# Two-layer mixer and product-key expert network with adaptive normalisation

A Trainium2 kernel in Tile, and a series of changes to it. Each change is traced through the code, then its result is given.

Each of two layers runs `mixer` (attention, pooling and convolution branches, then an output projection) and `peer` (product-key top-16 selection, then a sum over 128 chunks of experts). Weights stream through `prep_raw`, `prep_hi` and `prep_lo`: a DMA into a `wr` tile (5 slots), a rounded high part by ScalarE into `wh` (3 slots), and the remainder by VectorE or GpSimd into `wl` (3 slots). The lists `raws`, `half` and `ready` carry these tiles in first-in, first-out order, and `mm` adds three TensorE products per column into a PSUM bank. Tile derives the semaphores from the tile accesses, and a tile's slot is free again once its last reader is done. `peer` fills the time of its one-hot loop with `do_A` chunks whose results wait in the DRAM tile `Sd`; from index `AHEAD` on, `do_A` results wait in `gelu_q`.

## The inputs

The reference program's inputs, by name, type and shape:

~~~text
x: float32 [1, 512, 1024]
c: float32 [1, 1024]
positions: int32 [1, 512]
norm1_g: float32 [2, 1024]
norm2_g: float32 [2, 1024]
w_ada: float32 [2, 1024, 6144]
b_ada: float32 [2, 6144]
w_in: float32 [2, 1024, 1792]
q_norm_g: float32 [2, 64]
k_norm_g: float32 [2, 64]
attn_sink: float32 [2, 8]
conv_w: float32 [2, 3, 256]
pool_w: float32 [2, 4, 64, 64]
pool_scale: float32 [2, 256]
w_out: float32 [2, 1024, 1024]
peer_wq: float32 [2, 1024, 2048]
peer_keys: float32 [2, 2, 128, 128]
peer_u: float32 [2, 16384, 1024]
peer_v: float32 [2, 16384, 1024]
~~~

## The kernel

This version passes the check below. Parts that the changes do not touch are left out, as marked.

~~~python
import math
from contextlib import ExitStack
import numpy as np
import concourse.bass as bass
import concourse.tile as tile
from concourse import mybir
from concourse.masks import make_identity
F32 = mybir.dt.float32
F32R = mybir.dt.float32r
F16 = mybir.dt.float16
BF16 = mybir.dt.bfloat16
I32 = mybir.dt.int32
U32 = mybir.dt.uint32
AF = mybir.ActivationFunctionType
ALU = mybir.AluOpType
AX = mybir.AxisListType
PSUM = bass.MemoryType.PSUM
DRAM = bass.MemoryType.DRAM
P = 128
D = 1024
NC = 8
S = 512
DEPTH = 2
NH = 8
NKEY = 128
TOPK = 16
NPAIR = NH * TOPK
DT = 384
NIN = 14
NCHUNK = 128
EPS = 1e-6
MASKV = -1e30
THETA = 500000.0
GSC = 16384.0
AHEAD = 44
TB = 32
IG = 4
WR = 5
POOL_WINDOWS = (2, 4, 8, 16)
C_SELA = 0
C_ROT = C_SELA + 5 * 32
C_ICNT = C_ROT + 128
C_SELB = C_ICNT + 1024
C_MIX = C_SELB + 5 * 128
C_MASK = C_MIX
C_INVF = C_MASK + 384
C_END = C_INVF + 1
# ... lines 48 to 72 left out
class Build:
    def __init__(self, ctx, tc, A, out, depth=DEPTH, dbg=None):
# ... lines 75 to 82 left out
        self.cp = ctx.enter_context(tc.tile_pool(name="cp", bufs=1))
        self.wp = ctx.enter_context(tc.tile_pool(name="wp", bufs=2))
        self.psA = ctx.enter_context(tc.tile_pool(name="psA", bufs=2, space=PSUM))
        self.dp = ctx.enter_context(tc.tile_pool(name="dramp", bufs=1, space=DRAM))
    def n(self, s):
        self.uid += 1
        return f"{s}_{self.uid}"
    def bankA(self):
        return self.psA.tile([P, 512], F32, tag="A", name=self.n("pa"))
    def bank(self, pool, tag, bufs):
        return pool.tile([P, 512], F32, tag=tag, name=self.n("pb"), bufs=bufs)
    def tap(self, key, ap):
        if key in self.dbg:
            self.nc.sync.dma_start(self.dbg[key], ap)
    def setup(self):
        nc, cp, A = self.nc, self.cp, self.A
        t = lambda shape, dt, nm: cp.tile(shape, dt, name=nm, tag=nm)
# ... lines 100 to 137 left out
        dg = self.wp.tile([P, NC, P], F32, tag="wr", name="dg", bufs=WR)
# ... lines 139 to 145 left out
    def setup2(self, tp):
        nc, cp, A = self.nc, self.cp, self.A
        t = lambda shape, dt, nm: cp.tile(shape, dt, name=nm, tag=nm)
# ... lines 149 to 151 left out
        self.trig = self.dp.tile([2, P, S], F32, name="trig", tag="trig")
        tmp = lambda nm, w=S, dt=F32: tp.tile([P, w], dt, tag=nm, name=self.n(nm), bufs=1)
# ... lines 154 to 189 left out
    def ada_load(self, l, part, c, w=None):
        if c == 0:
            self.modp[l, part] = self.cp.tile([P, NC], F32, name=f"mod{l}_{part}", tag=f"mod{l}_{part}")
        if w is None:
            w = self.wp.tile([P, D], F32, tag="wr", name=self.n("adaw"), bufs=WR)
        self.nc.sync.dma_start(w, self.A["w_ada"][l, part * NC + c])
        return w
    def ada_col(self, l, part, c, w=None, pool=False):
        nc = self.nc
        if w is None:
            w = self.ada_load(l, part, c)
        if pool:
            nc.gpsimd.tensor_tensor(w, w, self.cact, ALU.mult)
            return
        nc.vector.scalar_tensor_tensor(w, w, 1.0, self.cact, ALU.mult, ALU.mult,
                                       accum_out=self.modp[l, part][:, c:c + 1])
    def ada_fix(self, l, part, c0, c1):
        nc = self.nc
        m = self.modp[l, part][:, c0:c1]
        b = self.par["b_ada", l][:, part * NC + c0:part * NC + c1]
        nc.vector.tensor_tensor(m, m, b, ALU.add)
        if part in (1, 4):
            g = self.par["norm1" if part == 1 else "norm2", l][:, c0:c1]
            nc.vector.scalar_tensor_tensor(m, m, 1.0, g, ALU.add, ALU.mult)
    def ada(self, l, first=0):
        for part in range(first, 6):
            for c in range(NC):
                self.ada_col(l, part, c)
                if c == NC - 1:
                    self.ada_fix(l, part, 0, NC)
                    self.ready_parts.add((l, part))
                yield
    def stream_init(self, items):
        self.items = items
        self.pos = 0
        self.ready = []
        self.half = []
        self.raws = []
    def prep_raw(self):
        if self.pos < len(self.items):
            raw = self.wp.tile([P, D], F32, tag="wr", name=self.n("wr"), bufs=WR)
            self.nc.sync.dma_start(raw, self.items[self.pos])
            self.pos += 1
            self.raws.append(raw)
    def prep_hi(self, hi=None):
        if not self.raws:
            self.prep_raw()
        if not self.raws:
            return
        raw = self.raws.pop(0)
        if hi is None:
            hi = self.wp.tile([P, D], F32R, tag="wh", name=self.n("wh"), bufs=3)
        self.nc.scalar.copy(hi, raw)
        self.half.append((raw, hi))
    def prep_lo(self, eng=None, lo=None):
        if not self.half:
            return
        raw, hi = self.half.pop(0)
        if lo is None:
            lo = self.wp.tile([P, D], F32R, tag="wl", name=self.n("wl"), bufs=3)
        (eng or self.nc.vector).tensor_tensor(lo, raw, hi.bitcast(F32), ALU.subtract)
        self.ready.append((hi, lo))
    def prep(self, eng=None):
        while len(self.half) + len(self.ready) < 2 and (self.raws or self.pos < len(self.items)):
            self.prep_hi()
        if not self.ready:
            self.prep_lo(eng)
    def take(self, eng=None):
        self.prep(eng)
        return self.ready.pop(0)
    def mm(self, ps, w, hh, hl, width, cs, first, last):
        nc = self.nc
        hi, lo = w
        for c in cs:
            wh = hi[:, c * P:(c + 1) * P]
            wl = lo[:, c * P:(c + 1) * P]
            nc.tensor.matmul(ps[:, :width], wh, hh[c][:, :width], start=c == first, stop=False)
            nc.tensor.matmul(ps[:, :width], wh, hl[c][:, :width], start=False, stop=False)
            nc.tensor.matmul(ps[:, :width], wl, hh[c][:, :width], start=False, stop=c == last)
    def chunk(self, ps, hh, hl, width, eng=None):
        w = self.take(eng)
        self.prep_hi()
        self.prep_lo(eng)
        self.mm(ps, w, hh, hl, width, range(NC), 0, NC - 1)
    def chunk_multi(self, pss, hh, hl, step, eng=None, spare=None):
        n = len(pss)
        while len(self.half) + len(self.ready) < n:
            self.prep_hi()
        while len(self.ready) < n:
            self.prep_lo(eng)
        ws = [self.ready.pop(0) for _ in range(n)]
        for c in range(NC):
# ... lines 282 to 284 left out
            if c == (3 if n < 3 else 5):
                hi, lo = spare or (None, None)
                self.prep_hi(hi)
                self.prep_lo(eng, lo)
    def tables(self):
        self.nc.scalar.preload_act_table_set("natural_log_exp_and_others")
    def rsqrt(self, alloc, ms, rows, out, eps=False):
        nc = self.nc
        a, r = alloc()[:rows], out[:rows]
        t = ms
        cut = [slice(0, S // 2), slice(S // 2, S)]
        if eps:
            t = alloc()[:rows]
            nc.vector.tensor_scalar(t, ms, EPS, None, ALU.add)
        for h in cut:
            nc.scalar.activation(a[:, h], t[:, h], AF.Ln)
        for h in cut:
            nc.scalar.activation(r[:, h], a[:, h], AF.Exp, scale=-0.5)
        for h in cut:
            nc.vector.tensor_tensor(a[:, h], r[:, h], r[:, h], ALU.mult)
        for h in cut:
            nc.vector.scalar_tensor_tensor(a[:, h], a[:, h], -0.5, t[:, h], ALU.mult, ALU.mult)
        for h in cut:
            nc.vector.scalar_tensor_tensor(r[:, h], a[:, h], 1.5, r[:, h], ALU.add, ALU.mult)
        return r
    def norm_eps(self, sq):
        self.nc.vector.tensor_scalar(sq, sq, EPS * NC, None, ALU.add)
    def norm_sum(self, ms, sq, first, last):
        self.nc.tensor.matmul(ms, self.onesD, sq, start=first, stop=last)
    def warm(self, ps, n):
        for _ in range(n):
            self.nc.tensor.matmul(ps, self.iota, self.iota4.rearrange("p a b -> p (a b)"), start=True, stop=True)
    def norm_apply(self, alloc, x, l, which):
# ... lines 318 to 320 left out
        def low(c, tmp):
            nc.vector.scalar_tensor_tensor(hl[:, c], tmp, sh[:, c:c + 1], hh[:, c].bitcast(F32),
                                           ALU.add, ALU.subtract)
        prev = None
        for c in range(NC):
# ... lines 326 to 334 left out
    def mixer(self, l, ada):
        nc, tc, A, x = self.nc, self.tc, self.A, self.x
        hh, hl, hc, lc = self.hh, self.hl, self.hc, self.lc
        with tc.tile_pool(name=f"mix{l}", bufs=1) as mp, \
                tc.tile_pool(name=f"mixps{l}", bufs=4, space=PSUM) as psm:
            bankB = lambda: self.bank(psm, "B", 4)
            bankC = lambda: self.bank(psm, "C", 1)
            bankE = lambda: self.bank(psm, "E", 1)
            t = lambda shape, dt, nm, **k: mp.tile(shape, dt, tag=nm, name=self.n(nm), **k)
            tmp_ = lambda: t([P, S], F32, "tmp", bufs=4)
            ch = t([P, 4, S], F32R, "ch")
            cl = t([P, 4, S], F32R, "cl")
# ... lines 347 to 366 left out
            def loads():
# ... lines 368 to 377 left out
                for gi in range(4):
                    o = (gi % 2) * 64
                    ld.dma_start(pw[o:o + 64, gi // 2, o:o + 64], A["pool_w"][l, gi])
            pre = lambda k: None
            ap1 = self.norm_apply(tmp_, x, l, 1)
            spare = None
            if l == 0:
                flat = lambda a: a.rearrange("p a b -> p (a b)")
                prs = [flat(t([P, 4, 384], F32, "pr", bufs=3))[:, 0:D] for _ in range(3)]
                ch_, qk_ = flat(ch), flat(qk)
                slots = [qk_[:, 0:D], qk_[:, D:2 * D], *prs, flat(trig), cst[:, 0:D]]
                slot = lambda k: slots[k if k < 7 else (k - 7) % 6]
                spare = (ch_[:, 0:D], ch_[:, D:2 * D])
                loaded, used = [0], [0]
                def col_load():
                    k = loaded[0]
                    if k < 2 * NC:
                        loaded[0] += 1
                        self.ada_load(0, k % 2, k // 2, slot(k))
                def col_use():
                    k = used[0]
                    if k < 2 * NC:
                        used[0] += 1
                        self.ada_col(0, k % 2, k // 2, slot(k), k % 2 == 0)
                def fix(c):
                    w = slot(2 * c)
                    nc.scalar.activation(w, w, AF.Copy, accum_out=self.modp[0, 0][:, c:c + 1])
                    for part in range(2):
                        self.ada_fix(0, part, c, c + 1)
                    while loaded[0] < 2 * NC and loaded[0] - (7 if loaded[0] < 13 else 6) <= 2 * c + 1:
                        col_load()
                for k in range(7):
# ... lines 410 to 413 left out
                for c in range(0, NC, 2):
# ... lines 415 to 420 left out
                    self.norm_sum(ms, sq[0], c == 0, c == NC - 2)
                self.tables()
                for k in range(4):
                    col_use()
                self.prep_hi()
                self.prep_lo(nc.gpsimd)
                for c in range(2):
                    fix(c)
                self.rsqrt(tmp_, ms, P, self.rn)
                for k in range(2):
                    self.prep_hi()
                    self.prep_lo(nc.gpsimd)
                for k in range(2):
                    col_use()
# ... lines 435 to 449 left out
            else:
                for k in range(2):
                    self.prep_raw()
                loads()
                step = lambda c: next(ap1, None)
            bg = self.stepper(ada)
            msq = bankC()
            sqs = {}
            def qk_raw(i, ps):
                sqs[i] = tmp_()
                if i % 2:
                    nc.scalar.activation(sqs[i], ps, AF.Square)
                nc.vector.tensor_copy(qk[:, i], ps)
                if i % 2 == 0:
                    nc.scalar.activation(sqs[i], ps, AF.Square)
            def qk_ms(i):
                nc.tensor.matmul(msq[:32], self.selA[:, i], sqs[i], start=i == 0, stop=i == 4)
# ... lines 467 to 470 left out
            for i in range(n0):
                qk_raw(i, pss[i])
            self.prep_hi()
            pre(1)
            todo = list(range(n0))
            for i in range(n0, 5):
                ps = self.bankA()
                self.chunk(ps, hc, lc, S, nc.gpsimd)
                for k in todo:
                    qk_ms(k)
                todo = [i]
                qk_raw(i, ps)
                pre(2)
                bg(2)
            self.tables()
            ps = self.bankA()
            self.chunk(ps, hc, lc, S, nc.gpsimd)
            qk_ms(4)
            nc.scalar.copy(vT, ps)
            gsel = t([32, 5, P], F32, "gsel")
            nc.vector.tensor_tensor(gsel[:, 0], self.selB[:, 0], qkg[:, 0], ALU.mult)
            nc.vector.tensor_tensor(gsel[:, 1:5], self.selB[:, 1:5],
                                    qkg[:, 1:2].broadcast_to([32, 4, P]), ALU.mult)
            r = self.rsqrt(tmp_, msq[:32], 32, t([P, S], F32, "rqk"), True)
            pre(9)
            self.tables()
            def pool_in(c):
                ps = self.bankA()
                self.chunk(ps, hc, lc, S, None if c else nc.gpsimd)
                u = t([P, S + 16], F32, "pu", bufs=2)
                nc.gpsimd.memset(u, 0.0)
                nc.scalar.copy(u[:, 8:8 + S], ps)
                s2 = t([P, S + 16], F32, "ps2", bufs=1)
                s4 = t([P, S + 16], F32, "ps4", bufs=1)
                g = nc.gpsimd
                g.tensor_tensor(s2[:, 1:528], u[:, 0:527], u[:, 1:528], ALU.add)
                g.tensor_tensor(s4[:, 2:527], s2[:, 1:526], s2[:, 3:528], ALU.add)
                dst = t([P, S], F32, "pm", bufs=2)
                if c == 0:
                    g.tensor_tensor(dst[0:64], s2[0:64, 8:520], self.icnt[0:64, 0], ALU.mult)
                    g.tensor_tensor(dst[64:128], s4[64:128, 8:520], self.icnt[64:128, 0], ALU.mult)
                else:
                    s8 = t([P, S + 16], F32, "ps2", bufs=1)
                    s16 = t([P, S + 16], F32, "ps4", bufs=1)
                    g.tensor_tensor(s8[:, 4:525], s4[:, 2:523], s4[:, 6:527], ALU.add)
                    g.tensor_tensor(s16[64:128, 8:520], s8[64:128, 4:516], s8[64:128, 12:524], ALU.add)
                    g.tensor_tensor(dst[0:64], s8[0:64, 8:520], self.icnt[0:64, 1], ALU.mult)
                    g.tensor_tensor(dst[64:128], s16[64:128, 8:520], self.icnt[64:128, 1], ALU.mult)
                g.tensor_tensor(dst, dst, u[:, 8:520], ALU.subtract)
                return dst
            def pool_out(c, dst):
                ps = bankB()
                nc.tensor.matmul(ps, pw[:, c], dst, start=True, stop=True)
                nc.scalar.activation(ch[:, 2 + c], ps, AF.Copy, scale=psc[:, c:c + 1])
                nc.vector.scalar_tensor_tensor(cl[:, 2 + c], ps, psc[:, c:c + 1], ch[:, 2 + c].bitcast(F32),
                                               ALU.mult, ALU.subtract)
            def qk_norm(i):
                b = bankB()
                nc.tensor.matmul(b, gsel[:, i], r, start=True, stop=True)
                nc.vector.tensor_tensor(qk[:, i], qk[:, i], b, ALU.mult)
            def qk_rope(i):
                b = bankB()
                nc.tensor.matmul(b, self.rot, qk[:, i], start=True, stop=True)
                tmp = tmp_()
                nc.vector.tensor_tensor(tmp, b, self.sinT, ALU.mult)
                (nc.gpsimd if i > 1 else nc.vector).tensor_tensor(qk[:, i], qk[:, i], self.cosT, ALU.mult)
                nc.vector.tensor_tensor(qk[:, i], qk[:, i], tmp, ALU.add)
            us, convs = [], []
            def conv_gate(c):
                ps = self.bankA()
                self.chunk(ps, hc, lc, S)
                cc = t([P, S + 2], F32, "cc", bufs=2)
                nc.vector.memset(cc[:, 0:1], 0.0)
                nc.vector.memset(cc[:, S + 1:S + 2], 0.0)
                nc.scalar.copy(cc[:, 1:S + 1], ps)
                us.append(cc)
            def conv_mid(c):
                ps = self.bankA()
                self.chunk(ps, hc, lc, S)
                u = us[c]
                nc.vector.tensor_tensor(u[:, 1:S + 1], ps, u[:, 1:S + 1], ALU.mult)
                y = t([P, S], F32, "cy", bufs=2)
                nc.vector.tensor_scalar(y, u[:, 1:S + 1], convw[:, c, 1:2], None, ALU.mult)
                nc.vector.scalar_tensor_tensor(y, u[:, 0:S], convw[:, c, 0:1], y, ALU.mult, ALU.add)
                nc.vector.scalar_tensor_tensor(y, u[:, 2:S + 2], convw[:, c, 2:3], y, ALU.mult, ALU.add)
                convs.append(y)
            def conv_out(c):
                ps = self.bankA()
                self.chunk(ps, hc, lc, S)
                conv_end(c, ps)
            def conv_end(c, ps):
                y = convs[c]
                nc.vector.tensor_tensor(y, y, ps, ALU.mult)
                nc.scalar.copy(ch[:, c], y)
                nc.vector.tensor_tensor(cl[:, c], y, ch[:, c].bitcast(F32), ALU.subtract)
            pm0 = pool_in(0)
            bg(2)
# ... lines 568 to 595 left out
            def span(n_):
                k0, k1 = max(n_ - 1, 0), min(n_ + 2, 4)
                return k0, k1, (k1 - k0) * P
            def att_scores(n_, g):
                k0, k1, w = span(n_)
# ... lines 601 to 617 left out
                es = t([P, 4], F32, "es", bufs=3)
                nc.vector.tensor_tensor(es, sk, nm, ALU.subtract)
                nc.vector.tensor_scalar(nm, nm, -1.0, None, ALU.mult)
                sm = t([P, 4], F32, "sm", bufs=3)
# ... lines 622 to 625 left out
                nc.scalar.activation(es, es, AF.Exp)
                return pr, sm, es
            def att_norm(n_, pr, sm, es):
                w = span(n_)[2]
                nc.vector.tensor_tensor(sm, sm, es, ALU.add)
                nc.vector.reciprocal(sm, sm)
                for j in range(4):
                    if j < 2:
                        nc.vector.tensor_scalar(pr[:, j, :w], pr[:, j, :w], sm[:, j:j + 1], None, ALU.mult)
                    else:
                        nc.scalar.activation(pr[:, j, :w], pr[:, j, :w], AF.Copy, scale=sm[:, j:j + 1])
            def att_turn(n_, g, pr):
                pts = []
                for kb in range(span(n_)[2] // P):
                    b = bankE() if kb == 1 else self.bankA()
                    for j in range(4):
                        nc.tensor.transpose(b[:, j * P:(j + 1) * P], pr[:, j, kb * P:(kb + 1) * P], self.ident)
                    pt = t([P, 512], F32, "pt", bufs=3)
                    (nc.scalar.copy if kb == 1 else nc.vector.tensor_copy)(pt, b)
                    pts.append(pt)
                return pts
            def att_out(n_, g, pts, av):
                k0, pb = span(n_)[0], g * 64
                for kb, pt in enumerate(pts):
                    nc.tensor.matmul(av[pb:pb + 64], v[:, k0 + kb, pb:pb + 64], pt,
                                     start=kb == 0, stop=kb == len(pts) - 1)
            order = [(n_, g) for n_ in range(4) for g in range(2)]
            ps1, w1 = self.bankA(), self.take()
            self.prep_hi()
            self.prep_lo()
            self.mm(ps1, w1, hc, lc, S, range(4), 0, NC - 1)
            att = {0: att_scores(*order[0])}
# ... lines 658 to 662 left out
            cat_l = lc[0:4] + [cl[:, c] for c in range(4)]
            av, wo, pso, late = None, [], [], None
            for idx, (n_, g) in enumerate(order):
                pts = att_turn(n_, g, att.pop(idx)[0])
                if late:
                    late()
                    late = None
                if idx < 7:
                    att_norm(order[idx + 1][0], *att[idx + 1])
                if idx < 6:
                    att[idx + 2] = att_scores(*order[idx + 2])
                else:
                    wo.append(self.take(nc.gpsimd))
                    pso.append(self.bankA() if idx == 6 else bankB())
                    self.mm(pso[-1], wo[-1], cat_h, cat_l, S, range(4, 8), 4, -1)
                if g == 0:
                    av = bankC()
                att_out(n_, g, pts, av)
                bg(1)
                if g == 1:
                    dst = hh[:, 0:4, n_ * P:(n_ + 1) * P]
                    av4 = av.rearrange("p (a b) -> p a b", a=4)
                    def late(dst=dst, av4=av4, n_=n_):
                        nc.vector.tensor_copy(dst, av4)
                        nc.vector.tensor_tensor(hl[:, 0:4, n_ * P:(n_ + 1) * P], av4, dst.bitcast(F32),
                                                ALU.subtract)
            late()
            g1 = self.modp[l, 2]
            ms = bankC()
            for c in range(NC):
                if c < 2:
                    ps = pso[c]
                    if c == 0:
                        self.prep_lo(nc.gpsimd)
                    self.mm(ps, wo[c], cat_h, cat_l, S, range(4), 4, 3)
                    if c == 0:
                        self.prep_hi()
                else:
                    ps = self.bankA()
                    self.chunk(ps, cat_h, cat_l, S, nc.gpsimd)
                nc.vector.scalar_tensor_tensor(x[:, c], ps, g1[:, c:c + 1], x[:, c], ALU.mult, ALU.add)
                if c == NC - 1:
                    self.tables()
                sq = t([P, S], F32, "rqk") if c == 0 else tmp_()
                nc.scalar.activation(sq, x[:, c], AF.Square)
                if c == 0:
                    sqsum = sq
                    self.norm_eps(sq)
                elif c < NC - 1:
                    nc.gpsimd.tensor_tensor(sqsum, sqsum, sq, ALU.add)
                bg(1)
            self.norm_sum(ms, sqsum, True, False)
            self.norm_sum(ms, sq, False, True)
            self.warm(bankE(), 20)
            self.rsqrt(tmp_, ms, P, self.rn)
            while (l, 4) not in self.ready_parts:
                next(ada)
            self.tap(f"xm{l}", x)
    def peer(self, l, bg, bg2):
        nc, tc, A, x = self.nc, self.tc, self.A, self.x
        hh, hl, hc, lc = self.hh, self.hl, self.hc, self.lc
        Gd = self.dp.tile([DT // TB, P, NCHUNK, TB], F32, name=f"Gd{l}", tag="Gd")
        pss = [self.bankA(), self.bankA()]
        with tc.tile_pool(name=f"nrm{l}", bufs=1) as npool:
            alloc = lambda: npool.tile([P, S], F32, tag="tmp", name=self.n("tmp"), bufs=4)
            ap2 = self.norm_apply(alloc, x, l, 2)
            self.chunk_multi(pss, hc, lc, lambda c: next(ap2), nc.gpsimd)
            self.prep_hi()
            next(ap2, None)
        with ExitStack() as ctx:
            pp = ctx.enter_context(tc.tile_pool(name=f"peer{l}", bufs=1))
            t = lambda shape, dt, nm, **k: pp.tile(shape, dt, tag=nm, name=self.n(nm), **k)
# ... lines 735 to 739 left out
            Sd = self.dp.tile([AHEAD, P, DT], F32, name=f"Sd{l}", tag="Sd")
            def do_A(eng=None):
                i = done[0]
                done[0] += 1
                ps = self.bankA()
                self.chunk(ps, hc, lc, DT, eng)
                ga = t([P, DT], F32, "ga", bufs=4)
                nc.scalar.activation(ga, ps[:, :DT], AF.Gelu)
                if i < AHEAD:
                    nc.scalar.dma_start(Sd[i], ga)
                else:
                    gelu_q.append(ga)
            with ExitStack() as c2:
                psk = c2.enter_context(tc.tile_pool(name=f"pks{l}", bufs=6, space=PSUM))
                bankB = lambda: self.bank(psk, "B", 6)
                kp = c2.enter_context(tc.tile_pool(name=f"topk{l}", bufs=1))
                u = lambda shape, dt, nm, **k: kp.tile(shape, dt, tag=nm, name=self.n(nm), **k)
                c4 = c2.enter_context(ExitStack())
                tk = c4.enter_context(tc.tile_pool(name=f"tk{l}", bufs=1))
                tu = lambda shape, dt, nm, **k: tk.tile(shape, dt, tag=nm, name=self.n(nm), **k)
                gates = u([P, 4, NH * TOPK], F32, "ge")
                V = tu([P, 2, 4, NH, TOPK], F32, "V")
                I = tu([P, 2, 4, NH, TOPK], U32, "I")
                T = tu([P, 4, NH, TOPK], F32, "T")
                Pi = tu([P, 4, NH, TOPK], U32, "Pi")
                with ExitStack() as c3:
                    sp = c3.enter_context(tc.tile_pool(name=f"stg1_{l}", bufs=1))
                    su = lambda shape, dt, nm, **k: sp.tile(shape, dt, tag=nm, name=self.n(nm), **k)
                    keys = su([P, 2, P], F32, "keys")
                    nc.sync.dma_start(keys, A["peer_keys"][l])
                    def scores(h, hf, q):
                        b = bankB()
                        for tt in range(4):
                            nc.tensor.matmul(b[:, tt * P:(tt + 1) * P], q[:, tt * P:(tt + 1) * P], keys[:, hf],
                                             start=True, stop=True)
                        s = su([P, S], F32, "s", bufs=3)
                        nc.scalar.copy(s, b)
                        self.top16([(V[:, hf, tt, h], I[:, hf, tt, h], s[:, tt * P:(tt + 1) * P])
                                    for tt in range(4)])
                    def pairs(h):
                        self.pairs16(su, V[:, :, :, h], T[:, :, h], Pi[:, :, h],
                                     nc.gpsimd if h < NH - 1 else nc.vector)
                    def gate_exp():
                        e = gates.rearrange("p t (a b) -> p (t a) b", a=NH)
                        T4 = T.rearrange("p t a b -> p (t a) b")
                        nc.vector.tensor_tensor(e, T4, T4[:, :, 0:1].broadcast_to([P, 4 * NH, TOPK]), ALU.subtract)
                        nc.scalar.activation(e, e, AF.Exp)
                    h3 = su([P, NC, P], F32, "h3")
                    nc.vector.tensor_tensor(h3, hh[:, :, DT:].bitcast(F32), hl[:, :, DT:].bitcast(F32), ALU.add)
                    pend = None
                    for h in range(NH):
                        for hf in range(2):
# ... lines 792 to 798 left out
                            if pend:
                                scores(*pend)
                                if hf == 1 and h > 0:
                                    pairs(h - 1)
                            pend = (h, hf, q)
                            if h == 1 and hf == 0:
                                for half in range(2):
                                    b = bankB()
                                    for j in range(4):
                                        nc.tensor.transpose(b[:, j * P:(j + 1) * P], h3[:, half * 4 + j], self.ident)
                                    nc.scalar.copy(htok[:, half * 512:(half + 1) * 512], b)
                    do_A(nc.gpsimd)
                    scores(*pend)
                    do_A(nc.gpsimd)
                    pairs(NH - 1)
                    for _ in range(2):
                        do_A(nc.gpsimd)
                    gate_exp()
                    for _ in range(2):
                        do_A(nc.gpsimd)
                If, ab = self.slots(u, tu, I, gates, Pi)
                c4.close()
                lk = c2.enter_context(tc.tile_pool(name=f"lk{l}", bufs=1))
                u = lambda shape, dt, nm, **k: lk.tile(shape, dt, tag=nm, name=self.n(nm), **k)
                ohp = c2.enter_context(tc.tile_pool(name=f"oh{l}", bufs=3))
                gst = c2.enter_context(tc.tile_pool(name=f"gst{l}", bufs=2))
                clk = [0.0, 0.0]
                def fill(dve, pe=0.0):
                    clk[0] += dve
                    clk[1] += pe
                    while clk[1] + 2.0 < clk[0] and done[0] < AHEAD - 5:
                        do_A(nc.gpsimd)
                        clk[1] += 3.95
                def operands(tt, ii, jj):
                    gate = gates[:, tt]
                    if tt == 3:
                        ef = u([P, NPAIR], F32, "ef")
                        nc.vector.tensor_scalar(ef, ii, float(NKEY), float(l * NKEY * NKEY), ALU.mult, ALU.add)
                        nc.vector.tensor_tensor(ef, ef, jj, ALU.add)
                        nc.vector.tensor_copy(eidx, ef)
                        nc.vector.tensor_copy(gate3, gate)
                        return None
                    if tt == 0:
                        self.tap(f"ii{l}", ii)
                        self.tap(f"jj{l}", jj)
                        self.tap(f"gate{l}", gate)
                    b = bankB()
                    for z, src in enumerate((ii, jj, gate)):
                        nc.tensor.transpose(b[:, z * P:(z + 1) * P], src, self.ident)
                    ij = u([P, 2, P], F16, "ij", bufs=2)
                    nc.scalar.copy(ij.rearrange("p a b -> p (a b)"), b[:, 0:256])
                    gg = u([P, 2, P], F16, "gg", bufs=2)
                    nc.scalar.activation(gg[:, 0], b[:, 256:384], AF.Copy, scale=GSC)
                    nc.vector.scalar_tensor_tensor(gg[:, 1], b[:, 256:384], GSC, gg[:, 0], ALU.mult, ALU.subtract)
                    return ij, gg
                ops = {}
                def onehots(tk_):
                    ij, gg = ops[tk_ // P]
                    o = tk_ % P
                    bc = lambda v_: v_[:, o:o + 8].rearrange("p (g t) -> p g t", t=4).unsqueeze(2) \
                        .broadcast_to([P, 2, P, 4])
                    io = self.iota4.unsqueeze(1).broadcast_to([P, 2, P, 4])
                    oh = ohp.tile([P, 3, 2, P, 4], F16, tag="oh", name=self.n("oh"))
                    oi = ohp.tile([P, 2, P, 4], F16, tag="oi", name=self.n("oi"), bufs=1)
                    nc.vector.tensor_tensor(oh[:, 0], io, bc(ij[:, 1]), ALU.is_equal)
                    nc.vector.tensor_tensor(oi, io, bc(ij[:, 0]), ALU.is_equal)
                    nc.vector.tensor_tensor(oh[:, 1], oi, bc(gg[:, 0]), ALU.mult)
                    nc.vector.tensor_tensor(oh[:, 2], oi, bc(gg[:, 1]), ALU.mult)
                    return oh
                r0 = self.lookup(u, ab, If, 0, 0)
                do_A(nc.gpsimd)
                r1 = self.lookup(u, ab, If, 0, 1)
                do_A(nc.gpsimd)
                do_A(nc.gpsimd)
                ops[0] = operands(0, r0, r1)
                do_A(nc.gpsimd)
                oh = onehots(0)
                for g8 in range(DT // 8):
                    tt, z = divmod(g8, P // 8)
                    nxt = onehots(g8 * 8 + 8) if g8 + 1 < DT // 8 else None
                    if z in (3, 7):
                        ops[tt + 1, z] = self.lookup(u, ab, If, tt + 1, z // 4)
                        fill(4.5)
                    elif z == 11:
                        ops[tt + 1] = operands(tt + 1, ops[tt + 1, 3], ops[tt + 1, 7])
                    if g8 % (TB // 8) == 0:
                        stg = gst.tile([P, NCHUNK, TB], F32, tag="stg", name=self.n("stg"))
                    for g in range(2):
                        b = bankB()
                        for k in range(4):
                            w = b[:, k * P:(k + 1) * P]
                            nc.tensor.matmul(w, oh[:, 0, g, :, k], oh[:, 1, g, :, k], start=True, stop=False)
                            nc.tensor.matmul(w, oh[:, 0, g, :, k], oh[:, 2, g, :, k], start=False, stop=True)
                        o = (g8 * 8 + g * 4) % TB
                        nc.scalar.activation(stg.rearrange("p i t -> p t i")[:, o:o + 4],
                                             b.rearrange("p (t i) -> p t i", t=4), AF.Copy, scale=1.0 / GSC)
                    fill(2.5, 0.95)
                    if (g8 + 1) % (TB // 8) == 0:
                        nc.scalar.dma_start(Gd[g8 // (TB // 8)], stg)
                    oh = nxt
            yps = ctx.enter_context(tc.tile_pool(name=f"yps{l}", bufs=6, space=PSUM))
            ys = [[self.bank(yps, "Y", 6) for _ in range(2)] for _ in range(3)]
            dn = ctx.enter_context(tc.tile_pool(name=f"dense{l}", bufs=2))
            d_ = lambda shape, dt, nm, b=2: dn.tile(shape, dt, tag=nm, name=self.n(nm), bufs=b)
            row = lambda: d_([P, D], F32, "row", 5)
            acc = d_([P, D], F32, "acc", 1)
            nc.gpsimd.memset(acc, 0.0)
            gts = {}
            def vload(i):
# ... lines 908 to 919 left out
                nc.scalar.copy(vh, vr)
                nc.vector.tensor_tensor(vl, vr, vh.bitcast(F32), ALU.subtract)
                return vh, vl, gts[old], ga
            def weights(ga, gt, i):
                nc.vector.tensor_tensor(ga.rearrange("p (b t) -> p b t", t=TB),
                                        ga.rearrange("p (b t) -> p b t", t=TB), gt[:, :, i % IG], ALU.mult)
                wh = d_([P, DT], F32R, "whi")
                wl = d_([P, DT], F32R, "wlo")
                nc.scalar.copy(wh, ga)
                yield
                nc.vector.tensor_tensor(wl, ga, wh.bitcast(F32), ALU.subtract)
                yield wh, wl
            def vmul(wh, wl, vh, vl, f, e):
                for tt in range(3):
                    a = wh[:, tt * P:(tt + 1) * P]
                    z = wl[:, tt * P:(tt + 1) * P]
                    y0, y1 = ys[tt]
                    nc.tensor.matmul(y0, a, vh[:, 0:512], start=f, stop=False)
                    nc.tensor.matmul(y1, a, vh[:, 512:1024], start=f, stop=False)
# ... lines 939 to 942 left out
            def gather():
                KB = 8
                NB = NPAIR // KB
# ... lines 946 to 976 left out
            for i in range(NCHUNK):
                if k < AHEAD and k * NCHUNK <= i * AHEAD:
                    order.append(k)
                    k += 1
# ... lines 981 to 983 left out
            do_A()
            get = lambda i, v: weights(v[3] if i < AHEAD else gelu_q.pop(0), v[2], i)
            job = get(order[0], cur)
            next(job)
# ... lines 988 to 990 left out
            for s_, i in enumerate(order):
                nxt, wn = None, None
                if s_ + 1 < NCHUNK:
                    nxt = vload(order[s_ + 1])
                if i >= AHEAD and done[0] < NCHUNK:
                    do_A()
                if nxt:
# ... lines 998 to 1006 left out
                if s_ < 16:
                    bg(1)
                elif s_ % 5 == 0:
                    bg2(1)
                vmul(*w, cur[0], cur[1], s_ == 0, s_ == NCHUNK - 1)
                cur, w = nxt, wn
            gat(1000)
            bg(1000)
            while l + 1 < self.depth and (l + 1, 1) not in self.ready_parts:
                bg2(1)
            ytok = [row() for _ in range(3)] + [acc]
            for hf in range(2):
                for tt in range(3):
                    (nc.scalar.copy if tt % 2 else nc.vector.tensor_copy)(
                        ytok[tt][:, hf * 512:(hf + 1) * 512], ys[tt][hf])
            g2 = self.modp[l, 5]
            last = l + 1 == self.depth
            sq = lambda: row()[:, 0:S]
            ms = None if last else self.bank(yps, "Y", 6)
            sqs = []
            for c in range(NC):
                b = self.bankA() if c < 2 else self.bank(yps, "Y", 6)
                for tt in range(4):
                    nc.tensor.transpose(b[:, tt * P:(tt + 1) * P], ytok[tt][:, c * P:(c + 1) * P], self.ident)
                nc.vector.scalar_tensor_tensor(x[:, c], b, g2[:, c:c + 1], x[:, c], ALU.mult, ALU.add)
                if last:
# ... lines 1033 to 1039 left out
                nc.scalar.activation(sqs[c], x[:, c], AF.Square)
                if c % 2 and c < NC - 2:
                    nc.gpsimd.tensor_tensor(sqs[c], sqs[c], sqs[c - 1], ALU.add)
            if not last:
                self.tables()
                idle = self.bankA()
                self.warm(idle, 8)
# ... lines 1047 to 1062 left out
    def pairs16(self, u, V, T, Pi, eng):
        nc = self.nc
        v1, v2 = V[:, 0], V[:, 1]
        cand = u([P, 4, 64], F32, "cand", bufs=2)
        add = lambda o, a, b: eng.tensor_tensor(o, a, b, ALU.add)
        add(cand[:, :, 0:16], v2, v1[:, :, 0:1].broadcast_to([P, 4, 16]))
        add(cand[:, :, 16:24], v2[:, :, 0:8], v1[:, :, 1:2].broadcast_to([P, 4, 8]))
# ... lines 1070 to 1073 left out
        add(cand[:, :, 56:64], v1[:, :, 8:16], v2[:, :, 0:1].broadcast_to([P, 4, 8]))
        self.top16([(T[:, tt], Pi[:, tt], cand[:, tt]) for tt in range(4)])
    def slots(self, u, tu, I, e, Pi):
        nc = self.nc
# ... lines 1078 to 1099 left out
        nc.vector.tensor_copy(ab[:, 0].rearrange("p t a b -> p (t a b)"), a)
        nc.vector.tensor_tensor(ab[:, 1].rearrange("p t a b -> p (t a b)"), sf, w, ALU.subtract)
        e4 = e.rearrange("p t (a b) -> p (t a) b", a=NH)
        sm = tu([P, 4 * NH], F32, "gsm")
        nc.vector.tensor_reduce(sm, e4, AX.X, ALU.add)
        nc.vector.reciprocal(sm, sm)
        nc.vector.tensor_tensor(e4, e4, sm.unsqueeze(2).broadcast_to([P, 4 * NH, TOPK]), ALU.mult)
        return If, ab
    def lookup(self, u, ab, If, tt, z):
        nc = self.nc
        shp = [P, NH, TOPK, TOPK]
        rep = u(shp, F16, "rep", bufs=1)
        nc.scalar.copy(rep, If[:, z, tt].unsqueeze(3).broadcast_to(shp))
        oh = u(shp, F16, "soh", bufs=1)
        nc.vector.tensor_tensor(oh, self.iotaA.unsqueeze(1).broadcast_to(shp),
                                ab[:, z, tt].unsqueeze(2).broadcast_to(shp), ALU.is_equal)
        nc.vector.tensor_tensor(oh, oh, rep, ALU.mult)
        n = TOPK // 2
        while n > 1:
            nc.vector.tensor_tensor(oh[:, :, 0:n], oh[:, :, 0:n], oh[:, :, n:2 * n], ALU.add)
            n //= 2
        r = u([P, NPAIR], F32, f"sres{z}", bufs=2)
        nc.vector.tensor_tensor(r.rearrange("p (h k) -> p h k", h=NH), oh[:, :, 0], oh[:, :, 1], ALU.add)
        return r
    def run(self):
        A = self.A
# ... lines 1126 to 1140 left out
    def stepper(g):
        def bg(k):
            for _ in range(k):
                try:
                    next(g)
                except StopIteration:
                    return
        return bg
def layout(inp):
    f = lambda k: np.asarray(inp[k])
    L = DEPTH
# ... lines 1152 to 1157 left out
    def chunks(w):
        n = w.shape[-1] // P
        return np.ascontiguousarray(
            w.reshape(L, NC, P, n, P).transpose(0, 3, 2, 1, 4).reshape(L, n, P, NC * P))
# ... lines 1162 to 1186 left out
def kernel(**inputs):
# ... lines 1188 to 1191 left out
    for name, a in layout(inputs).items():
        a = np.ascontiguousarray(a)
        arrays[f"in_{name}_dram"] = a
        A[name] = nc.dram_tensor(f"in_{name}_dram", a.shape, mybir.dt.from_np(a.dtype), kind="ExternalInput").ap()
    out = nc.dram_tensor("out_0_dram", (P, NC, S), F32, kind="ExternalOutput").ap()
# ... lines 1197 to 1203 left out
~~~

## The check

Each version is built for the chip and then run in the instruction-level simulator with its race detector on. The run must end, and the outputs must be finite and agree with the reference within bounds. A version can fail by a data race (a PSUM bank conflict among them), a semaphore race, a deadlock, NaN or inf, wrong values, a read of memory that it has not written, or a refusal by the build. The simulator fills memory that was never written with NaN and refuses most reads of bytes that still belong to an earlier tile. Tile gives a tile its slot at its first write; tiles of one tag take their slots in the order in which the code first writes them, while other ready work may be reordered; a deadlock over slots is found when the kernel is built.

## Change 1, to the kernel above

~~~diff
--- before.py
+++ after.py
@@ -493,7 +493,6 @@
                                     qkg[:, 1:2].broadcast_to([32, 4, P]), ALU.mult)
             r = self.rsqrt(tmp_, msq[:32], 32, t([P, S], F32, "rqk"), True)
             pre(9)
-            self.tables()
             def pool_in(c):
                 ps = self.bankA()
                 self.chunk(ps, hc, lc, S, None if c else nc.gpsimd)
@@ -692,11 +691,7 @@
             for c in range(NC):
                 if c < 2:
                     ps = pso[c]
-                    if c == 0:
-                        self.prep_lo(nc.gpsimd)
                     self.mm(ps, wo[c], cat_h, cat_l, S, range(4), 4, 3)
-                    if c == 0:
-                        self.prep_hi()
                 else:
                     ps = self.bankA()
                     self.chunk(ps, cat_h, cat_l, S, nc.gpsimd)
~~~

The change drops the `self.tables()` call before `pool_in` and removes the `prep_lo` and `prep_hi` calls around the `mm` on `wo[0]` in the output loop of `mixer`. Two things are to be checked: whether every later `activation` runs with a table set that holds its function, and whether `chunk` at `c == 2` finds or prepares the right next pair through `half` and `ready`.

`self.tables()` only preloads `natural_log_exp_and_others`. An identical call stands before the v chunk, and the `rsqrt` after it uses `AF.Ln` and `AF.Exp`, both in that set. The Trainium skill's page "ScalarE: Activation LUTs" says that a compiler pass puts a table load before every activation that needs one. The dropped preload therefore changes no function that is evaluated.

Each `chunk` leaves one pair in `half` and one in `ready`; `prep_hi` and `prep_lo` after `w1` restore that. The `take` at `idx == 6` leaves one pair, and the `take` at `idx == 7` adds one and pops one. The output loop thus starts with two pairs in `wo` and one in `half`, which fill three `wh` slots.

At `c == 2`, `prep` counts one, calls `prep_hi` into the slot that the `mm` on `wo[0]` released, and finishes the older pair with `prep_lo`. `pop(0)` yields that older pair. The next `prep_hi` uses the slot of `wo[1]`. Two pairs are carried to `chunk_multi`, whose `prep_hi` at `c == 3` finds the third slot free.

Verdict: it passes the check.

Result: the version passed the check.

## Change 2, to the kernel above

~~~diff
--- before.py
+++ after.py
@@ -828,7 +828,8 @@
                     clk[1] += pe
                     while clk[1] + 2.0 < clk[0] and done[0] < AHEAD - 5:
                         do_A(nc.gpsimd)
-                        clk[1] += 3.95
+                        clk[1] += 3.6
+                ops = {}
                 def operands(tt, ii, jj):
                     gate = gates[:, tt]
                     if tt == 3:
~~~

The change lowers the `clk[1]` step per `do_A` in `fill` from 3.95 to 3.6 and adds an `ops = {}` before `operands`, leaving the later one in place. Two things are to be checked: whether `done[0]` stays within the bounds that `Sd` and `gelu_q` rely on for any number of `fill` calls, and whether `operands` and `onehots` use the dictionary that holds the entries.

The loop in `fill` tests `done[0] < AHEAD - 5`, which is 39, before every `do_A`. A `do_A` uses index `i = done[0]` and then adds one, so `fill` reaches index 38 and no further, whatever is added to `clk[1]`. The calls themselves add 48 times (2.5, 0.95) and 6 times 4.5, so `clk[0]` ends at 147 and `clk[1]` gets 45.6 from them. With 3.6 per `do_A` the loop stops after 28 calls, where the 3.95 step stops after 26.

Every such index is below `AHEAD`, 44, so the result goes to `Sd[i]`, which has 44 rows, and `gelu_q` gets nothing from `fill`. Each extra `chunk` takes one weight pair and prepares one, so the stream keeps its two carried pairs.

In this version `operands` returns `ij, gg` and does not touch `ops`. The second `ops = {}` runs before any store, and both the stores and `onehots` look the name up when they execute. All of them use the second dictionary; the first is dropped empty.

Verdict: it passes the check.

Result: the version passed the check.

## Change 3, on top of change 2

~~~diff
--- before.py
+++ after.py
@@ -493,7 +493,6 @@
                                     qkg[:, 1:2].broadcast_to([32, 4, P]), ALU.mult)
             r = self.rsqrt(tmp_, msq[:32], 32, t([P, S], F32, "rqk"), True)
             pre(9)
-            self.tables()
             def pool_in(c):
                 ps = self.bankA()
                 self.chunk(ps, hc, lc, S, None if c else nc.gpsimd)
@@ -850,9 +849,9 @@
                     nc.scalar.copy(ij.rearrange("p a b -> p (a b)"), b[:, 0:256])
                     gg = u([P, 2, P], F16, "gg", bufs=2)
                     nc.scalar.activation(gg[:, 0], b[:, 256:384], AF.Copy, scale=GSC)
-                    nc.vector.scalar_tensor_tensor(gg[:, 1], b[:, 256:384], GSC, gg[:, 0], ALU.mult, ALU.subtract)
-                    return ij, gg
-                ops = {}
+                    ops[tt] = ij, gg
+                    return lambda: nc.vector.scalar_tensor_tensor(gg[:, 1], b[:, 256:384], GSC, gg[:, 0],
+                                                                  ALU.mult, ALU.subtract)
                 def onehots(tk_):
                     ij, gg = ops[tk_ // P]
                     o = tk_ % P
@@ -871,7 +870,7 @@
                 r1 = self.lookup(u, ab, If, 0, 1)
                 do_A(nc.gpsimd)
                 do_A(nc.gpsimd)
-                ops[0] = operands(0, r0, r1)
+                operands(0, r0, r1)()
                 do_A(nc.gpsimd)
                 oh = onehots(0)
                 for g8 in range(DT // 8):
@@ -881,7 +880,9 @@
                         ops[tt + 1, z] = self.lookup(u, ab, If, tt + 1, z // 4)
                         fill(4.5)
                     elif z == 11:
-                        ops[tt + 1] = operands(tt + 1, ops[tt + 1, 3], ops[tt + 1, 7])
+                        late = operands(tt + 1, ops[tt + 1, 3], ops[tt + 1, 7])
+                    elif z == 12 and late:
+                        late()
                     if g8 % (TB // 8) == 0:
                         stg = gst.tile([P, NCHUNK, TB], F32, tag="stg", name=self.n("stg"))
                     for g in range(2):
~~~

The change drops `self.tables()` before `pool_in`, makes `operands` store `ops[tt]` itself, and defers the write of `gg[:, 1]` to a returned function called at `z == 12`. Two things are to be checked: whether `gg[:, 1]` is written before any `onehots` call reads it, and whether the `bankB` tile `b` keeps its slot until the deferred read without blocking later `bankB` tiles.

`operands` stores `ops[tt] = ij, gg` and returns the write of `gg[:, 1]`. For token tile 0, `operands(0, r0, r1)()` runs it before `onehots(0)`. For later tiles it is created at `z == 11` and called at `z == 12`. The first `onehots` on tile `tt + 1` has argument `g8 * 8 + 8` equal to 128 times `tt + 1`, which is `z == 15`, three iterations later, so Tile orders that read behind the write. For `tt + 1 == 3` the function returns `None`, `late` is false, and `ops[3]` is never read.

`b` is one of six `bankB` slots. Between its transposes and the call of `late()` the code writes only two more `bankB` tiles, those of iteration 11; a `do_A` in `fill` uses `bankA`. `late` needs `b` and `gg[:, 0]`, neither of which depends on a later bank, so it runs and `b` is released.

The dropped `self.tables()` was a preload only. The Trainium skill's ScalarE page says that a compiler pass loads the table set before every activation that needs it.

Verdict: it passes the check.

Result: the version passed the check.

## Change 4, on top of change 3

~~~diff
--- before.py
+++ after.py
@@ -493,6 +493,7 @@
                                     qkg[:, 1:2].broadcast_to([32, 4, P]), ALU.mult)
             r = self.rsqrt(tmp_, msq[:32], 32, t([P, S], F32, "rqk"), True)
             pre(9)
+            self.tables()
             def pool_in(c):
                 ps = self.bankA()
                 self.chunk(ps, hc, lc, S, None if c else nc.gpsimd)
@@ -691,11 +692,7 @@
             for c in range(NC):
                 if c < 2:
                     ps = pso[c]
-                    if c == 0:
-                        self.prep_lo(nc.gpsimd)
                     self.mm(ps, wo[c], cat_h, cat_l, S, range(4), 4, 3)
-                    if c == 0:
-                        self.prep_hi()
                 else:
                     ps = self.bankA()
                     self.chunk(ps, cat_h, cat_l, S, nc.gpsimd)
~~~

The change restores `self.tables()` before `pool_in` and removes the `prep_lo` and `prep_hi` calls around the `mm` on `wo[0]` in the output loop of `mixer`. Two things are to be checked: whether `take` at `c == 2` yields the next weight pair in stream order from `half` and `ready`, and whether the `wh` and `wl` slots it needs are released by the `mm` calls on `wo`.

`prep_raw` loads `self.items[self.pos]` and adds one to `pos`; `raws`, `half` and `ready` are all appended at the end and emptied with `pop(0)`. After the `take` at `idx == 7`, `half` holds one pair and `ready` none, and the two pairs before it are in `wo`. At `c == 2`, `prep` counts one, so `prep_hi` appends a newer pair behind the waiting one, and `prep_lo` finishes the older. `take` returns that older pair, the one that follows `wo[1]` in the stream.

At that point the `wh` slots belong to `wo[0]`, `wo[1]` and the older pair. The `mm` calls at `c == 0` and `c == 1` are the last readers of `wo`. Both precede `c == 2` in code and wait for no later weight tile, so they free two `wh` and two `wl` slots. The two `prep_hi` calls of `c == 2` use those `wh` slots. In `wl` the older pair gets the third slot and the newer pair the slot of `wo[0]`.

The loop ends with two carried pairs, so `chunk_multi` takes two and its `prep_hi` at `c == 3` has the third slot. The restored `self.tables()` only preloads a table set.

Verdict: it passes the check.

Result: the version passed the check.
